# A change to a kernel

A Trainium2 kernel in raw Bass for eight cores. Each change is traced through the code before it is run; then its result is given, and at the end why.

## The inputs

From the reference program:

~~~python
D_MODEL = 1024
BATCH = 2
SEQ = 8192
DEPTH = 1
D_FF = 2816
D_CONV = D_MODEL
CONV_WIDTH = 31
HEAD_DIM = 64
N_HEADS = D_MODEL // HEAD_DIM
N_KV_HEADS = 4
GROUP = N_HEADS // N_KV_HEADS
WINDOW = 128
ROPE_THETA = 10000.0
EPS = 1e-6
LN_EPS = 1e-5
NEG_INF = -1e30
SPLITS = (D_CONV, D_CONV, N_HEADS * HEAD_DIM, N_KV_HEADS * HEAD_DIM, N_KV_HEADS * HEAD_DIM, D_MODEL, D_MODEL)
D_IN = sum(SPLITS)
kernel_name = "hybrid_macaron_conv_swa_gated_block"
def setup_inputs(seed: int = 0) -> dict:
    key = jax.random.key(seed)
    ks = jax.random.split(key, 24)
    f32 = jnp.float32
    def w(k, shape, fan_in):
        return jax.random.normal(k, shape, f32) * (fan_in ** -0.5)
    def gain(k, n):
        return 1.0 + 0.02 * jax.random.normal(k, (DEPTH, n), f32)
    def small(k, shape):
        return 0.02 * jax.random.normal(k, shape, f32)
    x = jax.random.normal(ks[0], (BATCH, SEQ, D_MODEL), f32)
    positions = jnp.broadcast_to(jnp.arange(SEQ, dtype=jnp.int32)[None, :], (BATCH, SEQ))
    return {
        "x": x,
        "positions": positions,
        "ffn1_norm": gain(ks[1], D_MODEL),
        "ffn1_w_gate": w(ks[2], (DEPTH, D_MODEL, D_FF), D_MODEL),
        "ffn1_w_up": w(ks[3], (DEPTH, D_MODEL, D_FF), D_MODEL),
        "ffn1_w_down": w(ks[4], (DEPTH, D_FF, D_MODEL), D_FF),
        "mix_norm": gain(ks[5], D_MODEL),
        "w_in": w(ks[6], (DEPTH, D_MODEL, D_IN), D_MODEL),
        "conv_dw_w": w(ks[7], (DEPTH, CONV_WIDTH, D_CONV), CONV_WIDTH),
        "conv_dw_b": small(ks[8], (DEPTH, D_CONV)),
        "conv_ln_g": gain(ks[9], D_CONV),
        "conv_ln_b": small(ks[10], (DEPTH, D_CONV)),
        "conv_w_proj": w(ks[11], (DEPTH, D_CONV, D_MODEL), D_CONV),
        "attn_sinks": 0.5 * jax.random.normal(ks[12], (DEPTH, N_HEADS), f32),
        "attn_w_o": w(ks[13], (DEPTH, N_HEADS * HEAD_DIM, D_MODEL), N_HEADS * HEAD_DIM),
        "gate_b": small(ks[14], (DEPTH, 2 * D_MODEL)),
        "w_out": w(ks[15], (DEPTH, D_MODEL, D_MODEL), D_MODEL),
        "ffn2_norm": gain(ks[16], D_MODEL),
        "ffn2_w_gate": w(ks[17], (DEPTH, D_MODEL, D_FF), D_MODEL),
        "ffn2_w_up": w(ks[18], (DEPTH, D_MODEL, D_FF), D_MODEL),
        "ffn2_w_down": w(ks[19], (DEPTH, D_FF, D_MODEL), D_FF),
        "final_norm": 1.0 + 0.02 * jax.random.normal(ks[20], (D_MODEL,), f32),
    }
~~~

## The kernel

This version passes the check below. Parts that the changes do not touch are left out, as marked.

~~~python
import numpy as np
import concourse.bass as bass
import concourse.mybir as mybir
from concourse.bass_utils import run_bass_kernel_spmd
from contextlib import ExitStack
F32, BF16, I32 = mybir.dt.float32, mybir.dt.bfloat16, mybir.dt.int32
AF = mybir.ActivationFunctionType
ALU = mybir.AluOpType
AX = mybir.AxisListType
D = 1024; DFF = 2816; NFC = 22; SEQ = 8192; BATCH = 2
TOK = 2048; HALO = 128; TL = TOK + HALO; NT = 512; NTILE = TOK // NT
CW = 31; EPS = 1e-6; LN_EPS = 1e-5
NEG = -1.0e30
RW = 28 + NT
PI = float(np.pi); TWO_PI = float(2 * np.pi)
NBLK = 78
H = -1
UNITS = 16
NW = 8
NTM = 7
ACC = {"n2": 0, "n3": "wo", "n4": 1}
NRR = 3
LAG = 3
SLOT = 1.0
MAIN, EVERY = (0, 1, 2, 3), (4, 5, 0, 1, 2, 3)
C_FFN1, C_MIX, C_FFN2, C_FIN, C_DWB, C_LNG, C_LNB, C_GBC, C_GBA = range(9)
FFNS = [(0, 0), (0, 1), (0, 2), (1, 0), (0, 3), (1, 1), (1, 2), (1, 3)]
JOIN = 4
NEXT3 = {(0, 2): 0, (0, 3): 1, (1, 1): 2}
HOLD = {(1, 2, 5): [(("gout", 3, 6), 0.0)], (1, 2, 6): [(("wo", 3, 6), 0.0)]}
def width(t):
    return HALO if t == H else NT
def ffn_before(f, t, n=1):
    i = FFNS.index((f, t)) - n
    return FFNS[i] if i >= 0 else None
def first_pass(key):
    return key[0] == "A" and key[1] < NFC or key[0] == "D" and key[1] < 16
def weight_pass(t, key):
    return 0 if t == H or t == 1 and first_pass(key) else t
COST = {
    "gu": (3.5, 0.6, 1.4, 0), "dn": (4.75, 0.65, 0.7, 1.3), "n1s": (0, 5.0, 0, 0), "n1": (1.7, 3.9, 0, 0), "n1x": (0, 0, 6.0, 0),
    "n2": (0.7, 3.9, 0, 0), "n2x": (0, 0, 6.0, 0), "n3": (0.7, 3.9, 0, 0), "n3x": (0, 0, 6.0, 0), "n4": (0.7, 3.9, 0, 0), "n4x": (0, 0, 6.0, 0),
    "tab": (0, 3.8, 5.0, 0), "kv": (7.8, 2.8, 2.8, 3.5), "q": (2.0, 0.6, 1.4, 1.3), "qend": (0.3, 0, 1.4, 1.3), "glu": (3.5, 0.6, 0.7, 0),
    "conv": (2.2, 0.65, 0.7, 2.6), "at": (1.3, 3.8, 3.8, 2.2), "lns": (1.4, 4.5, 0.7, 0), "lnb": (0, 0, 0.7, 0), "lna": (0, 1.5, 1.6, 1.3),
    "gin": (3.5, 1.4, 0, 0), "gout": (3.5, 0, 1.4, 1.3), "wo": (1.75, 0.65, 0.7, 1.3),
}
LEAD = 14.0
TURN = 15.0
class Stream:
    def __init__(self):
        self.items = []
    def __call__(self, step, *after):
        self.items.append((step, after))
# ... lines 54 to 115 left out
        both = (H, t) if t == 0 else (t,)
# ... lines 117 to 124 left out
        def at():
            nonlocal k
            s(("at", t, k), *([(("at", t, k - 1), SLOT)] if k else []))
            k += 1
# ... lines 129 to 178 left out
EARLY = [("A", k) for k in range(29, 52, 2)]
EARLY_AT = [("gu", 0, 0, b) for b in range(10, 22, 2)] + [("dn", 0, 0, dc) for dc in range(1, 7)]
def kept_at(key):
    return 1 if second_ffn(key) and (key[0] == "D" or key[1] % 2) else 0
def second_ffn(key):
    return key[0] == "A" and key[1] >= 56 or key[0] == "D" and key[1] >= 16
def from_f32(t, key):
    return t <= kept_at(key) and key not in EARLY
def unit(w):
    return w // UNITS, w % UNITS // 4, w % 4 // 2, w % 2
def groups(st):
    kind, t = st[0], st[-1]
    if kind in ("n1", "n2", "n3", "n4"):
# ... lines 192 to 239 left out
    kind, t = st[0], st[-1]
# ... lines 241 to 268 left out
    def __init__(self):
        self.slot, self.before, self.holder, self.until = {}, {}, {}, {}
    def give(self, name, choice, start, end):
        i = min(choice, key=lambda c: self.until.get(c, (-1, -1)))
        assert self.until.get(i, (-1, -1))[0] <= start, (name, choice, start, {c: (self.until[c], self.holder[c]) for c in choice})
        self.slot[name], self.before[name] = i, self.holder.get(i)
        self.holder[i], self.until[i] = name, (end, len(self.slot))
# ... lines 276 to 278 left out
        at = {st: i for i, st in enumerate(steps)}
        self.blocks, self.block_of, self.last_group, self.fetch, self.keep = [], {}, [], {}, {}
        first, last = [], []
# ... lines 282 to 304 left out
    def __init__(self, h, unit=1):
        self.h, self.unit, self.n, self.at = h, unit, 0, {}
    def mark(self, *name):
        self.n += self.unit
        self.at[name] = self.n
        return self.unit
    def of(self, *name):
        return self.at.get(name, 0)
class Ghost:
    def __getattr__(self, name):
        return self
    def __call__(self, *a, **k):
        return self
class Eng:
    def __init__(self, e):
        self.e, self.passed = e, {}
    def wait_ge(self, tally, value):
        if value > self.passed.get(tally, 0):
            self.e.wait_ge(tally.h, value)
            self.passed[tally] = value
def build_nc():
    nc = bass.Bass("TRN2", target_bir_lowering=False, dynamic_dma_scratch_size=4096)
    dt = nc.dram_tensor
    xT_d = dt("xT", [D, TL], F32, kind="ExternalInput").ap()
    pos_d = dt("pos", [128, TL], I32, kind="ExternalInput").ap()
    masks_d = dt("masks", [128, 2, 256], F32, kind="ExternalInput").ap()
    wall_d = dt("wall", [NBLK, 128, 2048], F32, kind="ExternalInput").ap()
    wd_d = dt("wd", [32, 128, 1408], F32, kind="ExternalInput").ap()
    w2_d = dt("w2", [4, 128, 2048], F32, kind="ExternalInput").ap()
    cols_d = dt("cols", [128, 9, 8], F32, kind="ExternalInput").ap()
    misc_d = dt("misc", [128, 32], F32, kind="ExternalInput").ap()
    ident_d = dt("ident", [128, 128], F32, kind="ExternalInput").ap()
    pswap_d = dt("pswap", [128, 128], F32, kind="ExternalInput").ap()
    outT_d = dt("outT", [D, TOK], F32, kind="ExternalOutput").ap()
    wac_d = dt("wac", [NBLK + 4, 128, 2048], BF16, kind="Internal").ap()
# ... lines 340 to 343 left out
    with ExitStack() as es:
        def sb(name, shape, dtype):
            return es.enter_context(nc.sbuf_tensor(name, shape, dtype))
        tallies = []
        def sem(name, unit=1):
            y = Tally(es.enter_context(nc.semaphore(name)), unit)
            tallies.append(y)
            return y
        def sems(name, n, unit=16):
            return [sem(f"{name}{i}", unit) for i in range(n)]
        X = [sb(f"X{i}", [128, 8, NT], F32) for i in range(3)]
# ... lines 355 to 363 left out
        V = sb("V", [128, 5, 256], BF16)
        uT = sb("uT", [128, 3, NT], BF16)
        RR = sb("RR", [128, NRR, 4, RW], BF16)
        ws = sb("ws", [128, NW, 2048], BF16)
        tm = sb("tm", [128, NTM, NT], F32)
        qb = sb("qb", [128, 3, NT], BF16)
        acc2 = sb("acc2", [128, 2, NT], F32)
        lnA = sb("lnA", [128, NT], F32)
        lnB = sb("lnB", [128, NT], F32)
        accM = sb("accM", [128, NT], F32)
        acch = lnA[:, 0:HALO]
        S = sb("S", [128, 3, 4, 260], F32)
        Pr = sb("Pr", [128, 2, 4, 256], BF16)
        PT = sb("PT", [128, 2, 1024], BF16)
        sm = sb("sm", [128, 4, 4, 4], F32)
        cos_t = sb("cos_t", [128, NT], F32)
        sin_t = sb("sin_t", [128, NT], F32)
        masks = sb("masks_sb", [128, 2, 256], BF16)
        ident = sb("ident_sb", [128, 128], BF16)
        pswap = sb("pswap_sb", [128, 128], BF16)
        ones = sb("ones_sb", [128, 128], BF16)
        onesf = sb("onesf_sb", [128, 128], F32)
        cols = sb("cols_sb", [128, 9, 8], F32)
        hcols = sb("hcols_sb", [128, 9, 8], F32)
        misc = sb("misc_sb", [128, 32], F32)
        sink8 = sb("sink8_sb", [128, 16], F32)
        sflat = S[:].rearrange("p a b c -> p (a b c)")
        Xh = sflat[:, 0:1024].rearrange("p (a b) -> p a b", a=8)
        cos_h, sin_h = sflat[:, 1024:1152], sflat[:, 1152:1280]
        Hh = RR[:].rearrange("p a b c -> p (a b c)")[:, 0:NFC * HALO].rearrange("p (a b) -> p a b", a=NFC)
        ps = [es.enter_context(nc.psum_tensor(f"ps{i}", [128, NT], F32)) for i in range(8)]
        def x_of(t):
            return Xh if t == H else X[t % 3][:]
        def xn_of(t, f=None):
            return xnh if t == H else xnM[:] if f is None or (f, t) == (0, 1) else xnF[:]
        def h_of(f, t):
            return Hh if t == H else Hb1 if (f, t) == (0, 1) else Hb[:]
        def cos_of(t):
            return cos_h if t == H else cos_t[:]
        def sin_of(t):
            return sin_h if t == H else sin_t[:]
        def acc_of(what, t):
            return acch if t == H else accM[:] if what == "wo" else acc2[:, FFNS.index((what, t)) % 2, :]
        def bank(*name):
            return ps[plan.banks.slot[name]]
        def tile(*name):
            return tm[:, plan.tm.slot[name], :]
        def block(t, key):
            s = ws[:, plan.ws.slot[plan.block_of[weight_pass(t, key), key]], :]
            if key[0] == "D":
                return s[:, 0:1408].rearrange("p (j c) -> p j c", j=11)
            if key[0] == "W":
                return s.rearrange("p (x g c) -> p x g c", x=2, g=4)
            return s.rearrange("p (k c) -> p k c", k=8)
        mm = sem("mm")
# ... lines 419 to 446 left out
        uk = sem("uk")
        cv = sem("cv")
        csq = sem("csq")
        ca = sem("ca")
        lm, lv, lr, lb = sem("lm"), sem("lv"), sem("lr"), sem("lb")
        ly, lz = sem("ly"), sem("lz")
        lt = sem("lt")
        lc = sem("lc")
        sk = sem("sk")
        mk, mx, nx, rc = sem("mk"), sem("mx"), sem("nx"), sem("rc")
        ex = sem("ex")
        pn = sem("pn")
        pt = sem("pt")
        ao = sem("ao")
        gg = sem("gg")
        gp_ = sem("gp")
        mg = sem("mg")
        def bank_free(name):
            k, r = name[0], name[1:]
            if k in ("n1", "n2", "n3", "n4"):
                return rt, rt.of("ln", *name)
            if k == "g":
# ... lines 469 to 477 left out
            if k == "v":
                return vk, vk.of(*r)
            if k == "gb":
                return gt, gt.of(*r)
            if k == "ga":
                return uk, uk.of(*r)
            if k == "cv":
                return cv, cv.of(*r)
            if k == "sc":
                return mk, mk.of(*r)
            if k == "tr":
                return pt, pt.of(*r)
            if k == "ov":
                return ao, ao.of(*r)
            if k == "p1":
                return lb, lb.of(*r)
            if k == "p2":
                return lv, lv.of(*r)
            if k in ("pgc", "pga"):
# ... lines 497 to 517 left out
        def landed(n):
            y = (wl if from_f32(*plan.blocks[n]) else wc)[plan.ws.slot[n]]
            return y, y.of(n)
        def source(key, copy):
            if key[0] == "D":
                return (wdc_d if copy else wd_d)[key[1]]
            if key[0] == "W":
                return wac_d[NBLK + key[1]] if copy else w2_d[key[1]]
            return (wac_d if copy else wall_d)[key[1]]
        def slot(n):
            s = ws[:, plan.ws.slot[n], :]
            return s[:, 0:1408] if plan.blocks[n][1][0] == "D" else s
        def slot_free(e, n):
            m = plan.ws.before[n]
            if m is not None:
                e.wait_ge(mm, mm.of(*plan.last_group[m]))
                y = wk[plan.ws.slot[m]]
                e.wait_ge(y, y.of(m))
        def pe_program(pe):
            mul = pe.e.matmul
            def begin(*name):
                before = plan.banks.before[name]
                if before is not None:
                    pe.wait_ge(*bank_free(before))
                return bank(*name)
            def weights(t, key):
                pe.wait_ge(*landed(plan.block_of[weight_pass(t, key), key]))
                return block(t, key)
            def project(name, t, key, sub, rhs, N, ready=None):
                w = weights(t, key)
                p = begin(*name)
                for c in range(8):
                    if ready:
                        ready(c)
                    m = mul(p[:, 0:N], lhsT=w[:, c, sub * 128:sub * 128 + 128], rhs=rhs[:, c, 0:N], start=c == 0, stop=c == 7)
                m.then_inc(mm.h, mm.mark(*name))
            for st in steps:
                kind, t = st[0], st[-1]
                if kind == "n1":
                    N = width(t)
# ... lines 558 to 563 left out
                elif kind in ("n2", "n3", "n4"):
                    N = width(t)
# ... lines 566 to 585 left out
                elif kind == "kv":
                    N = width(t)
# ... lines 588 to 601 left out
                elif kind in ("q", "qend"):
# ... lines 603 to 606 left out
                    if qc:
                        p = begin("qr", t, qc - 1)
                        pe.wait_ge(qc_, qc_.of("q", t, qc - 1))
                        mul(p[:, :], lhsT=pswap[:], rhs=qb[:, plan.qb.slot["q", t, qc - 1], :], start=True, stop=True).then_inc(mm.h, mm.mark("qr", t, qc - 1))
                elif kind == "glu":
# ... lines 612 to 614 left out
                elif kind == "conv":
                    t, cc = st[1:]
                    w = weights(t, ("W", cc // 2))
                    p = begin("cv", t, cc)
                    pe.wait_ge(rl[cc % NRR], rl[cc % NRR].of(t, cc, 3))
                    for j in range(8):
                        for g in range(4):
# ... lines 622 to 624 left out
                elif kind == "at":
                    t, k = st[1:]
                    w = t * UNITS + k
                    if k < UNITS:
                        _, bl, gp, ip = unit(w)
                        p = [begin("sc", w, e) for e in range(2)]
                        pe.wait_ge(rk, rk.of("k", t, gp))
                        if t and bl == 0:
                            pe.wait_ge(ck, ck.of("k", t))
                        elif bl == 0:
                            pe.wait_ge(rk, rk.of("k", H, gp))
                        pe.wait_ge(rk, rk.of("q", t, gp * 4 + 2 * ip + 1))
                        for ii in range(2):
                            for e in range(2):
                                m = mul(p[e][:, ii * 256:ii * 256 + 256], lhsT=qa[64 * e:64 * e + 64, gp * 4 + 2 * ip + ii, bl * 128:bl * 128 + 128],
                                        rhs=kT[64 * e:64 * e + 64, gp, bl * 128:bl * 128 + 256], start=True, stop=True)
                        m.then_inc(mm.h, mm.mark("sc", w))
                    if 3 <= k < UNITS + 3:
                        u = w - 3
                        p = begin("tr", u)[:].bitcast(BF16)
                        pe.wait_ge(pn, pn.of(u))
                        for kt in range(2):
                            for j in range(4):
                                c0 = (kt * 4 + j) * 128
                                m = pe.e.transpose(p[:, c0:c0 + 128], Pr[:, u % 2, j, kt * 128:kt * 128 + 128], ident[:])
                        m.then_inc(mm.h, mm.mark("tr", u))
                    if k >= 4:
                        u = w - 4
                        _, bl, gp, ip = unit(u)
                        p = begin("ov", u // 2) if ip == 0 else bank("ov", u // 2)
                        pe.wait_ge(pt, pt.of(u))
                        pe.wait_ge(vk, vk.of(t, bl))
                        for kt in range(2):
                            for e in range(2):
                                g = 2 * gp + e
                                m = mul(p[64 * e:64 * e + 64, ip * 256:ip * 256 + 256], lhsT=V[:, bl + kt, g * 64:g * 64 + 64],
                                        rhs=PT[:, u % 2, kt * 512 + e * 256:kt * 512 + e * 256 + 256], start=kt == 0, stop=kt == 1)
                        m.then_inc(mm.h, mm.mark("ov", u))
                elif kind == "lns":
                    p = begin("p1", t)
                    pe.wait_ge(ca, ca.of("q", t, 7))
                    mul(p[:, :], lhsT=onesf[:], rhs=lnA[:], start=True, stop=True).then_inc(mm.h, mm.mark("p1", t))
                    p = begin("p2", t)
                    mul(p[:, :], lhsT=onesf[:], rhs=lnB[:], start=True, stop=True).then_inc(mm.h, mm.mark("p2", t))
                elif kind == "gin":
                    t, dc = st[1:]
                    project(("pgc", t, dc), t, ("A", 36 + 2 * dc), 0, xnM, NT)
                    project(("pga", t, dc), t, ("A", 36 + 2 * dc), 1, xnM, NT)
                elif kind == "gout":
                    t, dc = st[1:]
                    project(("ppc", t, dc), t, ("A", 37 + 2 * dc), 0, cT(), NT, lambda c: pe.wait_ge(lc, lc.of(t, c)))
                    project(("ppa", t, dc), t, ("A", 37 + 2 * dc), 1, qa, NT, lambda c: pe.wait_ge(ao, ao.of((t * UNITS + UNITS) // 2 - 1)))
                elif kind == "wo":
                    t, dc = st[1:]
                    w = weights(t, ("A", 52 + dc // 2))
                    p = begin("wo", t, dc)
                    for c in range(8):
                        pe.wait_ge(mg, mg.of(t, c))
                        m = mul(p[:, :], lhsT=w[:, c, dc % 2 * 128:dc % 2 * 128 + 128], rhs=merged(c), start=c == 0, stop=c == 7)
                    m.then_inc(mm.h, mm.mark("wo", t, dc))
        def merged(c):
            return cvo[:, c, 256:512].bitcast(BF16)
        def cT():
            return cvo.bitcast(BF16)[:, :, 0:NT]
        def act_program(act):
            f_ = act.e.activation
            def fill_tile(*name):
                before = plan.tm.before[name]
                if before is not None:
                    act.wait_ge(*tile_free(before))
                return tile(*name)
            def square(src, N, first, name, ready):
                act.wait_ge(*ready)
                out = first if first is not None else fill_tile("sq", *name)
                f_(out=out[:, 0:N], in_=src, func=AF.Square).then_inc(sq.h, sq.mark(*name))
            act.e.dma_start(out=cols[:], in_=cols_d).then_inc(k_cols.h, k_cols.mark(0))
            for c in range(1, 8, 2):
                act.e.dma_start(out=X[0][:, c, :], in_=xT_d[128 * c:128 * c + 128, HALO:HALO + NT]).then_inc(xl[c].h, xl[c].mark(0, c))
            for st in steps:
                kind, t = st[0], st[-1]
                if kind == "n1s":
                    N = width(t)
# ... lines 707 to 724 left out
                elif kind == "gu":
                    f, t, b = st[1:]
                    N = width(t)
# ... lines 728 to 730 left out
                elif kind == "dn":
                    f, t, dc = st[1:]
                    N = width(t)
# ... lines 734 to 742 left out
                elif kind == "tab":
                    N = width(t)
                    act.wait_ge(tb, tb.of(t, 8))
                    f_(out=sin_of(t)[:, 0:N], in_=tile("tab", t, 2)[:, 0:N], func=AF.Sin, scale=misc[:, 1:2]).then_inc(ts.h, ts.mark("sin", t))
                    f_(out=cos_of(t)[:, 0:N], in_=tile("tab", t, 3)[:, 0:N], func=AF.Sin, scale=-1.0, bias=misc[:, 4:5]).then_inc(ts.h, ts.mark("cos", t))
                elif kind == "kv":
                    N = width(t)
                    for gp in range(2):
                        act.wait_ge(mm, mm.of("k", t, gp))
                        before = plan.qb.before["k", t, gp]
                        if before is not None:
                            act.wait_ge(mm, mm.of(before[0] + "r", *before[1:]))
                        f_(out=qb[:, plan.qb.slot["k", t, gp], 0:N], in_=bank("k", t, gp)[:, 0:N], func=AF.Copy).then_inc(qc_.h, qc_.mark("k", t, gp))
                    for bl in range(N // 128):
                        act.wait_ge(mm, mm.of("v", t, bl))
                        s = 0 if t == H else 1 + bl
                        if s == 4 and t:
                            act.wait_ge(ck, ck.of("v", t))
                        f_(out=V[:, s, :], in_=bank("v", t, bl)[:, 0:256], func=AF.Copy).then_inc(vk.h, vk.mark(t, bl))
                elif kind == "q":
                    t, qc = st[1:]
                    act.wait_ge(mm, mm.of("q", t, qc))
                    before = plan.qb.before["q", t, qc]
                    if before is not None:
                        act.wait_ge(mm, mm.of(before[0] + "r", *before[1:]))
                    f_(out=qb[:, plan.qb.slot["q", t, qc], :], in_=bank("q", t, qc)[:, :], func=AF.Copy).then_inc(qc_.h, qc_.mark("q", t, qc))
                elif kind == "glu":
                    t, cc = st[1:]
                    N = width(t)
                    act.wait_ge(mm, mm.of("gb", t, cc))
                    out = fill_tile("glu", t, cc)
                    f_(out=out[:, 0:N], in_=bank("gb", t, cc)[:, 0:N], func=AF.Tanh, scale=0.5).then_inc(gt.h, gt.mark(t, cc))
                elif kind == "conv":
                    t, cc = st[1:]
                    act.wait_ge(cv, cv.of(t, cc))
                    out = lnB[:] if cc == 0 else fill_tile("sq", "conv", t, cc)
                    if cc == 0 and t:
                        act.wait_ge(ly, ly.of("scale", t - 1, 7))
                    f_(out=out, in_=cvo[:, cc, :], func=AF.Square).then_inc(csq.h, csq.mark(t, cc))
                elif kind == "at":
                    t, k = st[1:]
                    w = t * UNITS + k
                    if 1 <= k <= UNITS:
                        u = w - 1
                        act.wait_ge(nx, nx.of(u))
                        for h in range(4):
                            f_(out=S[:, u % 3, h, 0:257], in_=S[:, u % 3, h, 0:257], func=AF.Exp, scale=0.125, bias=sm[:, u % 4, 1, h:h + 1],
                               accum_out=sm[:, u % 4, 2, h:h + 1]).then_inc(ex.h, ex.mark(u, h))
                    if 3 <= k < UNITS + 3:
                        u = w - 3
                        act.wait_ge(mm, mm.of("tr", u))
                        if u >= 2:
                            act.wait_ge(mm, mm.of("ov", u - 2))
                        f_(out=PT[:, u % 2, :], in_=bank("tr", u)[:].bitcast(BF16), func=AF.Copy).then_inc(pt.h, pt.mark(u))
                elif kind == "lns":
                    act.wait_ge(mm, mm.of("p1", t))
                    out = fill_tile("lns", t)
                    f_(out=out, in_=bank("p1", t)[:, :], func=AF.Square, scale=1.0 / D).then_inc(lm.h, lm.mark(t))
                    act.wait_ge(lv, lv.of(t))
                    f_(out=out, in_=out, func=AF.Ln, bias=misc[:, 3:4]).then_inc(lr.h, lr.mark("ln", t))
                    act.wait_ge(lr, lr.of("ln", t))
                    f_(out=lnB[:], in_=out, func=AF.Exp, scale=-0.5).then_inc(lr.h, lr.mark("exp", t))
                elif kind == "lna" and 1 <= st[2] <= 8:
                    t, cc = st[1], st[2] - 1
                    y = cvo[:, cc, :]
                    act.wait_ge(lz, lz.of(t, cc))
                    f_(out=y, in_=y, func=AF.Identity, scale=hcols[:, C_LNG, cc:cc + 1], bias=hcols[:, C_LNB, cc:cc + 1]).then_inc(lt.h, lt.mark("affine", t, cc))
                    out = fill_tile("lna", t, cc)
                    act.wait_ge(lt, lt.of("affine", t, cc))
                    f_(out=out, in_=y, func=AF.Tanh).then_inc(lt.h, lt.mark("tanh", t, cc))
                elif kind == "gin":
                    t, dc = st[1:]
                    for x, y, col in (("pgc", "gc", C_GBC), ("pga", "ga", C_GBA)):
                        act.wait_ge(mm, mm.of(x, t, dc))
                        out = fill_tile(y, t, dc)
                        f_(out=out, in_=bank(x, t, dc)[:, :], func=AF.Tanh, scale=0.5, bias=hcols[:, col, dc:dc + 1]).then_inc(gg.h, gg.mark(x, t, dc))
        def dve_program(dve):
            stt, tt, tsc, cp = dve.e.scalar_tensor_tensor, dve.e.tensor_tensor, dve.e.tensor_scalar, dve.e.tensor_copy
            def fill_tile(*name):
                before = plan.tm.before[name]
                if before is not None:
                    dve.wait_ge(*tile_free(before))
                return tile(*name)
            def rotary(what, t, i, N):
                dve.wait_ge(ts, ts.of("cos", t))
                dve.wait_ge(mm, mm.of(what + "r", t, i))
                a = fill_tile("r1", what, t, i)
                tt(out=a[:, 0:N], in0=bank(what, t, i)[:, 0:N], in1=cos_of(t)[:, 0:N], op=ALU.mult).then_inc(r1.h, r1.mark(what, t, i))
                b = fill_tile("r2", what, t, i)
                tt(out=b[:, 0:N], in0=bank(what + "r", t, i)[:, 0:N], in1=sin_of(t)[:, 0:N], op=ALU.mult).then_inc(r2.h, r2.mark(what, t, i))
            dve.e.memset(ones[:], 1.0).then_inc(fill.h, fill.mark("ones"))
            dve.e.memset(onesf[:], 1.0).then_inc(fill.h, fill.mark("onesf"))
            dve.wait_ge(k_cols, k_cols.of(0))
            tsc(out=hcols[:], in0=cols[:], scalar1=0.5, scalar2=None, op0=ALU.mult).then_inc(fill.h, fill.mark("hcols"))
            dve.wait_ge(k_misc, k_misc.of(0))
            tsc(out=sink8[:], in0=misc[:, 16:32], scalar1=8.0, scalar2=None, op0=ALU.mult).then_inc(fill.h, fill.mark("sink"))
            for st in steps:
                kind, t = st[0], st[-1]
# ... lines 841 to 875 left out
                elif kind == "tab":
                    N = width(t)
# ... lines 878 to 886 left out
                    dve.wait_ge(tb, tb.of(t, 2))
                    cp(out=r, in_=i).then_inc(tb.h, tb.mark(t, 3))
                    dve.wait_ge(tb, tb.of(t, 3))
                    stt(out=r, in0=r, scalar=-TWO_PI, in1=a, op0=ALU.mult, op1=ALU.add).then_inc(tb.h, tb.mark(t, 4))
                    dve.wait_ge(tb, tb.of(t, 4))
                    tsc(out=w, in0=r, scalar1=PI, scalar2=-TWO_PI, op0=ALU.is_gt, op1=ALU.mult).then_inc(tb.h, tb.mark(t, 5))
                    dve.wait_ge(tb, tb.of(t, 5))
                    tt(out=r, in0=r, in1=w, op=ALU.add).then_inc(tb.h, tb.mark(t, 6))
                    dve.wait_ge(tb, tb.of(t, 6))
                    tsc(out=r, in0=r, scalar1=-PI, scalar2=PI, op0=ALU.max, op1=ALU.min).then_inc(tb.h, tb.mark(t, 7))
                    dve.wait_ge(tb, tb.of(t, 7))
                    stt(out=w, in0=r, scalar=-1.0, in1=r, op0=ALU.mult, op1=ALU.max).then_inc(tb.h, tb.mark(t, 8))
                elif kind == "kv":
                    for gp in range(2):
# ... lines 901 to 905 left out
                elif kind == "glu":
                    t, cc = st[1:]
                    N = width(t)
# ... lines 909 to 912 left out
                    dve.wait_ge(ul[i % 3], ul[i % 3].of(i - 3))
                    stt(out=out, in0=tile("glu", t, cc)[:, 0:N], scalar=1.0, in1=bank("ga", t, cc)[:, 0:N], op0=ALU.add, op1=ALU.mult).then_inc(uk.h, uk.mark(t, cc))
                elif kind == "conv":
                    t, cc = st[1:]
                    dve.wait_ge(mm, mm.of("cv", t, cc))
                    tsc(out=cvo[:, cc, :], in0=bank("cv", t, cc)[:, :], scalar1=0.5, scalar2=cols[:, C_DWB, cc:cc + 1], op0=ALU.mult,
                        op1=ALU.add).then_inc(cv.h, cv.mark(t, cc))
                elif kind == "at":
                    t, k = st[1:]
                    w = t * UNITS + k
                    if 2 <= k < UNITS + 2:
                        u = w - 2
                        dve.wait_ge(ex, ex.of(u, 3))
                        dve.e.reciprocal(out=sm[:, u % 4, 3, :], in_=sm[:, u % 4, 2, :]).then_inc(rc.h, rc.mark(u))
                    if k < UNITS:
                        bl = unit(w)[1]
                        var = 1 if t == 0 and bl == 0 else 0
                        dve.wait_ge(k_masks, k_masks.of(0))
                        dve.wait_ge(mm, mm.of("sc", w))
                        if w >= 3:
                            dve.wait_ge(pn, pn.of(w - 3))
                        for e in range(2):
                            tt(out=S[:, w % 3, 2 * e:2 * e + 2, 0:256], in0=bank("sc", w, e)[:, :].rearrange("p (h k) -> p h k", h=2),
                               in1=masks[:, var:var + 1, :].to_broadcast([128, 2, 256]), op=ALU.add).then_inc(mk.h, mk.mark(w, e))
                        dve.wait_ge(mk, mk.of(w, 1))
                        dve.wait_ge(sk, sk.of(w))
                        dve.e.tensor_reduce(out=sm[:, w % 4, 0, :], in_=S[:, w % 3, :, 0:257], axis=AX.X, op=ALU.max).then_inc(mx.h, mx.mark(w))
                        dve.wait_ge(mx, mx.of(w))
                        tsc(out=sm[:, w % 4, 1, :], in0=sm[:, w % 4, 0, :], scalar1=-0.125, scalar2=None, op0=ALU.mult).then_inc(nx.h, nx.mark(w))
                    if k >= 4 and k % 2:
                        u = w - 4
                        _, bl, gp, ip = unit(u)
                        dve.wait_ge(mm, mm.of("ov", u))
                        cp(out=qa[:, gp * 4:gp * 4 + 4, bl * 128:bl * 128 + 128],
                           in_=bank("ov", u // 2)[:, :].rearrange("p (i q) -> p i q", i=4)).then_inc(ao.h, ao.mark(u // 2))
                elif kind == "lns":
                    y = tile("lns", t)
                    dve.wait_ge(mm, mm.of("p2", t))
                    dve.wait_ge(lm, lm.of(t))
                    stt(out=y, in0=bank("p2", t)[:, :], scalar=1.0 / D, in1=y, op0=ALU.mult, op1=ALU.subtract).then_inc(lv.h, lv.mark(t))
                elif kind == "lnb":
                    dve.wait_ge(lr, lr.of("exp", t))
                    stt(out=lnA[:], in0=bank("p1", t)[:, :], scalar=-1.0 / D, in1=lnB[:], op0=ALU.mult, op1=ALU.mult).then_inc(lb.h, lb.mark(t))
                elif kind == "lna":
                    t, i = st[1:]
                    if i < 8:
                        dve.wait_ge(lr, lr.of("exp", t))
                        tt(out=cvo[:, i, :], in0=cvo[:, i, :], in1=lnB[:], op=ALU.mult).then_inc(ly.h, ly.mark("scale", t, i))
                    if i >= 2:
                        cc = i - 2
                        dve.wait_ge(lt, lt.of("tanh", t, cc))
                        stt(out=cT()[:, cc, :], in0=tile("lna", t, cc), scalar=1.0, in1=cvo[:, cc, :], op0=ALU.add, op1=ALU.mult).then_inc(lc.h, lc.mark(t, cc))
                elif kind == "gout":
                    t, dc = st[1:]
                    for x, p, y in (("pgc", "ppc", "gc"), ("pga", "ppa", "ga")):
                        dve.wait_ge(gg, gg.of(x, t, dc))
                        dve.wait_ge(mm, mm.of(p, t, dc))
                        z = tile(y, t, dc)
                        stt(out=z, in0=z, scalar=1.0, in1=bank(p, t, dc)[:, :], op0=ALU.add, op1=ALU.mult).then_inc(gp_.h, gp_.mark(p, t, dc))
        def pool_program(pool):
            tt = pool.e.tensor_tensor
            for i, st in enumerate(steps):
# ... lines 975 to 994 left out
                if kind in ("dn", "wo") and st[-1]:
# ... lines 996 to 998 left out
                    pool.wait_ge(ak, ak.of(*st[:-1], st[-1] - 1))
                    tt(out=a[:, 0:N], in0=a[:, 0:N], in1=tile("sq", *st)[:, 0:N], op=ALU.add).then_inc(ak.h, ak.mark(*st))
                elif kind == "kv":
                    N = width(t)
                    if t > 0:
                        pool.wait_ge(mm, mm.of("ov", t * UNITS - 1))
                        pool.e.tensor_copy(out=kT[:, :, 0:128], in_=kT[:, :, NT:NT + 128]).then_inc(ck.h, ck.mark("k", t))
                        pool.e.tensor_copy(out=V[:, 0, :], in_=V[:, 4, :]).then_inc(ck.h, ck.mark("v", t))
                    for gp in range(2):
                        pool.wait_ge(r2, r2.of("k", t, gp))
                        pool.wait_ge(ck, ck.of("k", t))
                        out = kT[:, gp, 0:128] if t == H else kT[:, gp, 128:640]
                        tt(out=out, in0=tile("r1", "k", t, gp)[:, 0:N], in1=tile("r2", "k", t, gp)[:, 0:N], op=ALU.add).then_inc(rk.h, rk.mark("k", t, gp))
                elif kind in ("q", "qend"):
                    qc = 7 if kind == "qend" else st[2] - 1
                    t = st[1]
                    if qc >= 0:
                        pool.wait_ge(r2, r2.of("q", t, qc))
                        pool.wait_ge(mm, mm.of("ppa", t - 1, 7) if t else mm.of("dn", 0, 1, 7))
                        tt(out=qa[:, qc, :], in0=tile("r1", "q", t, qc), in1=tile("r2", "q", t, qc), op=ALU.add).then_inc(rk.h, rk.mark("q", t, qc))
                elif kind == "conv":
                    t, cc = st[1:]
                    if cc:
                        pool.wait_ge(cv, cv.of(t, cc))
                        if cc == 1:
                            if t == 0:
                                pool.wait_ge(xnk, xnk.of("n2", H, 7))
                            tt(out=lnA[:], in0=cvo[:, 0, :], in1=cvo[:, 1, :], op=ALU.add).then_inc(ca.h, ca.mark("s", t, cc))
                        else:
                            pool.wait_ge(ca, ca.of("q", t, cc - 1))
                            tt(out=lnA[:], in0=lnA[:], in1=cvo[:, cc, :], op=ALU.add).then_inc(ca.h, ca.mark("s", t, cc))
                        pool.wait_ge(csq, csq.of(t, cc))
                        tt(out=lnB[:], in0=lnB[:], in1=tile("sq", "conv", t, cc), op=ALU.add).then_inc(ca.h, ca.mark("q", t, cc))
                elif kind == "at":
                    t, k = st[1:]
                    w = t * UNITS + k
                    if k < UNITS:
                        pool.wait_ge(fill, fill.of("sink"))
                        pool.wait_ge(r2, r2.of("k", H, 1))
                        if w >= 3:
                            pool.wait_ge(pn, pn.of(w - 3))
                        so = w % 4 * 4
                        pool.e.tensor_copy(out=S[:, w % 3, :, 256:257], in_=sink8[:, so:so + 4].rearrange("p (h k) -> p h k", k=1)).then_inc(sk.h, sk.mark(w))
                    if 2 <= k < UNITS + 2:
                        u = w - 2
                        pool.wait_ge(rc, rc.of(u))
                        if u >= 2:
                            pool.wait_ge(mm, mm.of("tr", u - 2))
                        tt(out=Pr[:, u % 2, :, :], in0=S[:, u % 3, :, 0:256], in1=sm[:, u % 4, 3, :].rearrange("p (h k) -> p h k", k=1).to_broadcast([128, 4, 256]),
                           op=ALU.mult).then_inc(pn.h, pn.mark(u))
                elif kind == "lna" and st[2] < 8:
                    t, cc = st[1:]
                    y = cvo[:, cc, :]
                    pool.wait_ge(lb, lb.of(t))
                    pool.wait_ge(ly, ly.of("scale", t, cc))
                    tt(out=y, in0=y, in1=lnA[:], op=ALU.add).then_inc(lz.h, lz.mark(t, cc))
                elif kind == "gout":
                    t, dc = st[1:]
                    pool.wait_ge(gp_, gp_.of("ppa", t, dc))
                    pool.wait_ge(lc, lc.of(t, 7))
                    tt(out=merged(dc), in0=tile("gc", t, dc), in1=tile("ga", t, dc), op=ALU.add).then_inc(mg.h, mg.mark(t, dc))
        def sp_program(sp):
            dma = sp.e.dma_start
# ... lines 1062 to 1142 left out
    def rot(wh):
        n = wh.shape[1] // 64
        return wh.reshape(D, n, 2, 32)[:, :, ::-1, :].reshape(D, n * 64)
    def qchunk(w, qc):
        gp, i = qc // 4, qc % 4
        h0, h1 = 4 * (2 * gp) + i, 4 * (2 * gp + 1) + i
        return np.concatenate([w[:, h0 * 64:(h0 + 1) * 64], w[:, h1 * 64:(h1 + 1) * 64]], axis=1)
    blocks = []
    def ffn_blocks(wg, wu):
        for b in range(NFC):
            blocks.append(np.concatenate([wg[:, 128 * b:128 * b + 128], wu[:, 128 * b:128 * b + 128]], axis=1))
# ... lines 1154 to 1206 left out
                misc[:, 16 + gp * 8 + (i // 2) * 4 + e * 2 + i % 2] = sinks[4 * (2 * gp + e) + i]
    ident = np.eye(128, dtype=f)
    pswap = np.zeros((128, 128), f)
    mm = np.arange(128)
    pswap[np.where((mm % 64) < 32, mm + 32, mm - 32), mm] = 1.0
    return dict(wall=wall, wd=wd, cols=cols, w2=w2, misc=misc, ident=ident, pswap=pswap)
def _masks(first):
    q = np.arange(128)[:, None]
    s = np.arange(128)[None, :]
    cur = np.where(s <= q, 0.0, NEG).astype(np.float32)
    prev = np.where(s > q, 0.0, NEG).astype(np.float32)
    none = np.full((128, 128), NEG, np.float32) if first else prev
    m = np.stack([np.concatenate([prev, cur], axis=1), np.concatenate([none, cur], axis=1)], axis=1)
    return np.ascontiguousarray(m)
_NC_CACHE = {}
def kernel(**inputs):
    x = np.asarray(inputs["x"], np.float32)
    positions = np.asarray(inputs["positions"], np.int32)
    shared = _pack_shared(inputs)
    in_maps = []
    for c in range(8):
        b, ch = c // 4, c % 4
        t0 = ch * TOK
        xs = np.zeros((TL, D), np.float32)
        ps_ = np.zeros((TL,), np.int32)
        if ch == 0:
            xs[HALO:] = x[b, 0:TOK]
            ps_[HALO:] = positions[b, 0:TOK]
        else:
            xs[:] = x[b, t0 - HALO:t0 + TOK]
            ps_[:] = positions[b, t0 - HALO:t0 + TOK]
        m = dict(shared)
        m["xT"] = np.ascontiguousarray(xs.T)
        m["pos"] = np.ascontiguousarray(np.broadcast_to(ps_[None, :], (128, TL)))
        m["masks"] = _masks(ch == 0)
        in_maps.append(m)
    nc = build_nc()
    res = run_bass_kernel_spmd(nc, in_maps, core_ids=list(range(8)))
    out = np.empty((BATCH, SEQ, D), np.float32)
    for c in range(8):
        b, ch = c // 4, c % 4
        out[b, ch * TOK:(ch + 1) * TOK, :] = np.asarray(res.results[c]["outT"]).T
    return out
~~~

## The check

Each version is built for the chip and then run in the instruction-level simulator with its race detector on. The run must end, and the outputs must be finite and agree with the reference within bounds. A version can fail by a data race, a semaphore race, a deadlock, NaN or inf, wrong values, a read of memory that it has not written, or a refusal by the build. The simulator fills memory that was never written with NaN and refuses most reads of bytes that still belong to an earlier tile.

## Change 1, to the kernel above

~~~diff
--- before.py
+++ after.py
@@ -41,7 +41,7 @@
     "gu": (3.5, 0.6, 1.4, 0), "dn": (4.75, 0.65, 0.7, 1.3), "n1s": (0, 5.0, 0, 0), "n1": (1.7, 3.9, 0, 0), "n1x": (0, 0, 6.0, 0),
     "n2": (0.7, 3.9, 0, 0), "n2x": (0, 0, 6.0, 0), "n3": (0.7, 3.9, 0, 0), "n3x": (0, 0, 6.0, 0), "n4": (0.7, 3.9, 0, 0), "n4x": (0, 0, 6.0, 0),
     "tab": (0, 3.8, 5.0, 0), "kv": (7.8, 2.8, 2.8, 3.5), "q": (2.0, 0.6, 1.4, 1.3), "qend": (0.3, 0, 1.4, 1.3), "glu": (3.5, 0.6, 0.7, 0),
-    "conv": (2.2, 0.65, 0.7, 2.6), "at": (1.3, 3.8, 3.8, 2.2), "lns": (1.4, 4.5, 0.7, 0), "lnb": (0, 0, 0.7, 0), "lna": (0, 1.5, 1.6, 1.3),
+    "conv": (2.2, 0.65, 0.7, 2.6), "at": (1.1, 2.3, 3.4, 2.2), "lns": (1.4, 4.5, 0.7, 0), "lnb": (0, 0, 0.7, 0), "lna": (0, 1.5, 1.6, 1.3),
     "gin": (3.5, 1.4, 0, 0), "gout": (3.5, 0, 1.4, 1.3), "wo": (1.75, 0.65, 0.7, 1.3),
 }
 LEAD = 14.0
@@ -327,7 +327,7 @@
     dt = nc.dram_tensor
     xT_d = dt("xT", [D, TL], F32, kind="ExternalInput").ap()
     pos_d = dt("pos", [128, TL], I32, kind="ExternalInput").ap()
-    masks_d = dt("masks", [128, 2, 256], F32, kind="ExternalInput").ap()
+    masks_d = dt("masks", [128, 4, 128], F32, kind="ExternalInput").ap()
     wall_d = dt("wall", [NBLK, 128, 2048], F32, kind="ExternalInput").ap()
     wd_d = dt("wd", [32, 128, 1408], F32, kind="ExternalInput").ap()
     w2_d = dt("w2", [4, 128, 2048], F32, kind="ExternalInput").ap()
@@ -372,13 +372,13 @@
         lnB = sb("lnB", [128, NT], F32)
         accM = sb("accM", [128, NT], F32)
         acch = lnA[:, 0:HALO]
-        S = sb("S", [128, 3, 4, 260], F32)
-        Pr = sb("Pr", [128, 2, 4, 256], BF16)
-        PT = sb("PT", [128, 2, 1024], BF16)
+        S = sb("S", [128, 3, 4, 132], F32)
+        Pr = sb("Pr", [128, 2, 4, 128], BF16)
+        PT = sb("PT", [128, 2, 2, 512], BF16)
         sm = sb("sm", [128, 4, 4, 4], F32)
         cos_t = sb("cos_t", [128, NT], F32)
         sin_t = sb("sin_t", [128, NT], F32)
-        masks = sb("masks_sb", [128, 2, 256], BF16)
+        masks = sb("masks_sb", [128, 4, 128], BF16)
         ident = sb("ident_sb", [128, 128], BF16)
         pswap = sb("pswap_sb", [128, 128], BF16)
         ones = sb("ones_sb", [128, 128], BF16)
@@ -391,7 +391,11 @@
         Xh = sflat[:, 0:1024].rearrange("p (a b) -> p a b", a=8)
         cos_h, sin_h = sflat[:, 1024:1152], sflat[:, 1152:1280]
         Hh = RR[:].rearrange("p a b c -> p (a b c)")[:, 0:NFC * HALO].rearrange("p (a b) -> p a b", a=NFC)
-        ps = [es.enter_context(nc.psum_tensor(f"ps{i}", [128, NT], F32)) for i in range(8)]
+        psA = [es.enter_context(nc.psum_tensor(f"ps{i}", [128, NT], F32)) for i in range(4)]
+        psB = es.enter_context(nc.psum_tensor("psb", [128, 2, NT], F32))
+        psC = [es.enter_context(nc.psum_tensor(f"ps{i}", [128, NT], F32)) for i in (6, 7)]
+        ps = psA + [psB[:, 0, :], psB[:, 1, :]] + psC
+        joint = psB[:].rearrange("p e (i k) -> p (e i) k", i=2)
         def x_of(t):
             return Xh if t == H else X[t % 3][:]
         def xn_of(t, f=None):
@@ -453,10 +457,10 @@
         lt = sem("lt")
         lc = sem("lc")
         sk = sem("sk")
-        mk, mx, nx, rc = sem("mk"), sem("mx"), sem("nx"), sem("rc")
+        mc, mk, mx, nx, rc = sem("mc"), sem("mk"), sem("mx"), sem("nx"), sem("rc")
         ex = sem("ex")
         pn = sem("pn")
-        pt = sem("pt")
+        pt, pf, pp = sem("pt"), sem("pf"), sem("pp")
         ao = sem("ao")
         gg = sem("gg")
         gp_ = sem("gp")
@@ -484,7 +488,7 @@
             if k == "cv":
                 return cv, cv.of(*r)
             if k == "sc":
-                return mk, mk.of(*r)
+                return mk, mk.of(r[0])
             if k == "tr":
                 return pt, pt.of(*r)
             if k == "ov":
@@ -642,23 +646,23 @@
                     if 3 <= k < UNITS + 3:
                         u = w - 3
                         p = begin("tr", u)[:].bitcast(BF16)
+                        pe.wait_ge(pf, pf.of(u - 1))
                         pe.wait_ge(pn, pn.of(u))
-                        for kt in range(2):
-                            for j in range(4):
-                                c0 = (kt * 4 + j) * 128
-                                m = pe.e.transpose(p[:, c0:c0 + 128], Pr[:, u % 2, j, kt * 128:kt * 128 + 128], ident[:])
+                        for j in range(4):
+                            m = pe.e.transpose(p[:, j * 128:j * 128 + 128], Pr[:, u % 2, j, :], ident[:])
                         m.then_inc(mm.h, mm.mark("tr", u))
                     if k >= 4:
                         u = w - 4
                         _, bl, gp, ip = unit(u)
                         p = begin("ov", u // 2) if ip == 0 else bank("ov", u // 2)
+                        pe.wait_ge(pp, pp.of(u))
                         pe.wait_ge(pt, pt.of(u))
                         pe.wait_ge(vk, vk.of(t, bl))
                         for kt in range(2):
                             for e in range(2):
                                 g = 2 * gp + e
                                 m = mul(p[64 * e:64 * e + 64, ip * 256:ip * 256 + 256], lhsT=V[:, bl + kt, g * 64:g * 64 + 64],
-                                        rhs=PT[:, u % 2, kt * 512 + e * 256:kt * 512 + e * 256 + 256], start=kt == 0, stop=kt == 1)
+                                        rhs=PT[:, u % 2, kt, e * 256:e * 256 + 256], start=kt == 0, stop=kt == 1)
                         m.then_inc(mm.h, mm.mark("ov", u))
                 elif kind == "lns":
                     p = begin("p1", t)
@@ -786,14 +790,14 @@
                         u = w - 1
                         act.wait_ge(nx, nx.of(u))
                         for h in range(4):
-                            f_(out=S[:, u % 3, h, 0:257], in_=S[:, u % 3, h, 0:257], func=AF.Exp, scale=0.125, bias=sm[:, u % 4, 1, h:h + 1],
+                            f_(out=S[:, u % 3, h, 0:129], in_=S[:, u % 3, h, 0:129], func=AF.Exp, scale=0.125, bias=sm[:, u % 4, 1, h:h + 1],
                                accum_out=sm[:, u % 4, 2, h:h + 1]).then_inc(ex.h, ex.mark(u, h))
                     if 3 <= k < UNITS + 3:
                         u = w - 3
                         act.wait_ge(mm, mm.of("tr", u))
                         if u >= 2:
                             act.wait_ge(mm, mm.of("ov", u - 2))
-                        f_(out=PT[:, u % 2, :], in_=bank("tr", u)[:].bitcast(BF16), func=AF.Copy).then_inc(pt.h, pt.mark(u))
+                        f_(out=PT[:, u % 2, 0, :], in_=bank("tr", u)[:].bitcast(BF16)[:, 0:512], func=AF.Copy).then_inc(pf.h, pf.mark(u))
                 elif kind == "lns":
                     act.wait_ge(mm, mm.of("p1", t))
                     out = fill_tile("lns", t)
@@ -926,19 +930,31 @@
                         dve.e.reciprocal(out=sm[:, u % 4, 3, :], in_=sm[:, u % 4, 2, :]).then_inc(rc.h, rc.mark(u))
                     if k < UNITS:
                         bl = unit(w)[1]
-                        var = 1 if t == 0 and bl == 0 else 0
+                        out = S[:, w % 3, :, 0:128]
                         dve.wait_ge(k_masks, k_masks.of(0))
                         dve.wait_ge(mm, mm.of("sc", w))
                         if w >= 3:
                             dve.wait_ge(pn, pn.of(w - 3))
-                        for e in range(2):
-                            tt(out=S[:, w % 3, 2 * e:2 * e + 2, 0:256], in0=bank("sc", w, e)[:, :].rearrange("p (h k) -> p h k", h=2),
-                               in1=masks[:, var:var + 1, :].to_broadcast([128, 2, 256]), op=ALU.add).then_inc(mk.h, mk.mark(w, e))
-                        dve.wait_ge(mk, mk.of(w, 1))
+                        if t == 0 and bl == 0:
+                            m = tt(out=out, in0=joint[:, :, 0:128], in1=masks[:, 0:1, :].to_broadcast([128, 4, 128]), op=ALU.add)
+                        else:
+                            m = cp(out=out, in_=joint[:, :, 0:128])
+                        m.then_inc(mc.h, mc.mark(w))
+                        dve.wait_ge(mc, mc.of(w))
+                        dve.e.copy_predicated(out=out, mask=masks[:, 1:2, :].bitcast(mybir.dt.int16).to_broadcast([128, 4, 128]),
+                                              data=joint[:, :, 128:256]).then_inc(mk.h, mk.mark(w))
+                        dve.wait_ge(mk, mk.of(w))
                         dve.wait_ge(sk, sk.of(w))
-                        dve.e.tensor_reduce(out=sm[:, w % 4, 0, :], in_=S[:, w % 3, :, 0:257], axis=AX.X, op=ALU.max).then_inc(mx.h, mx.mark(w))
+                        dve.e.tensor_reduce(out=sm[:, w % 4, 0, :], in_=S[:, w % 3, :, 0:129], axis=AX.X, op=ALU.max).then_inc(mx.h, mx.mark(w))
                         dve.wait_ge(mx, mx.of(w))
                         tsc(out=sm[:, w % 4, 1, :], in0=sm[:, w % 4, 0, :], scalar1=-0.125, scalar2=None, op0=ALU.mult).then_inc(nx.h, nx.mark(w))
+                    if 3 <= k < UNITS + 3:
+                        u = w - 3
+                        dve.wait_ge(mm, mm.of("tr", u))
+                        if u >= 2:
+                            dve.wait_ge(mm, mm.of("ov", u - 2))
+                        tt(out=PT[:, u % 2, 1, :].rearrange("p (h q) -> p h q", h=4), in0=bank("tr", u)[:].bitcast(BF16)[:, 0:512].rearrange("p (h q) -> p h q", h=4),
+                           in1=masks[:, 2:3, :].to_broadcast([128, 4, 128]), op=ALU.mult).then_inc(pt.h, pt.mark(u))
                     if k >= 4 and k % 2:
                         u = w - 4
                         _, bl, gp, ip = unit(u)
@@ -1038,14 +1054,19 @@
                         if w >= 3:
                             pool.wait_ge(pn, pn.of(w - 3))
                         so = w % 4 * 4
-                        pool.e.tensor_copy(out=S[:, w % 3, :, 256:257], in_=sink8[:, so:so + 4].rearrange("p (h k) -> p h k", k=1)).then_inc(sk.h, sk.mark(w))
+                        pool.e.tensor_copy(out=S[:, w % 3, :, 128:129], in_=sink8[:, so:so + 4].rearrange("p (h k) -> p h k", k=1)).then_inc(sk.h, sk.mark(w))
                     if 2 <= k < UNITS + 2:
                         u = w - 2
                         pool.wait_ge(rc, rc.of(u))
                         if u >= 2:
                             pool.wait_ge(mm, mm.of("tr", u - 2))
-                        tt(out=Pr[:, u % 2, :, :], in0=S[:, u % 3, :, 0:256], in1=sm[:, u % 4, 3, :].rearrange("p (h k) -> p h k", k=1).to_broadcast([128, 4, 256]),
+                        tt(out=Pr[:, u % 2, :, :], in0=S[:, u % 3, :, 0:128], in1=sm[:, u % 4, 3, :].rearrange("p (h k) -> p h k", k=1).to_broadcast([128, 4, 128]),
                            op=ALU.mult).then_inc(pn.h, pn.mark(u))
+                    if 3 <= k < UNITS + 3:
+                        u = w - 3
+                        y = PT[:, u % 2, 0, :].rearrange("p (h q) -> p h q", h=4)
+                        pool.wait_ge(pf, pf.of(u))
+                        tt(out=y, in0=y, in1=masks[:, 3:4, :].to_broadcast([128, 4, 128]), op=ALU.mult).then_inc(pp.h, pp.mark(u))
                 elif kind == "lna" and st[2] < 8:
                     t, cc = st[1:]
                     y = cvo[:, cc, :]
@@ -1213,10 +1234,10 @@
 def _masks(first):
     q = np.arange(128)[:, None]
     s = np.arange(128)[None, :]
-    cur = np.where(s <= q, 0.0, NEG).astype(np.float32)
-    prev = np.where(s > q, 0.0, NEG).astype(np.float32)
-    none = np.full((128, 128), NEG, np.float32) if first else prev
-    m = np.stack([np.concatenate([prev, cur], axis=1), np.concatenate([none, cur], axis=1)], axis=1)
+    cur = (s <= q).astype(np.float32)
+    prev = (s > q).astype(np.float32)
+    none = np.full((128, 128), NEG if first else 0.0, np.float32)
+    m = np.stack([none, cur, cur.T, prev.T], axis=1)
     return np.ascontiguousarray(m)
 _NC_CACHE = {}
 def kernel(**inputs):
~~~

### Trace

**Step 1. The diff, in order.**
- `COST["at"]` changes, so the scheduler's inputs change.
- `masks_d` and `masks_sb` become `[128, 4, 128]`.
- `S` becomes `[128,3,4,132]`, `Pr` `[128,2,4,128]`, `PT` `[128,2,2,512]`.
- Banks 4 and 5 become one tensor `psB`; `ps` mixes tensors and APs; `joint` views both banks.
- New semaphores are `mc`, `pf`, `pp`.
- `bank_free("sc")` uses `mk.of(r[0])`.
- PE: four transposes instead of eight, a wait on `pf(u-1)`, and a wait on `pp(u)` before `ov`.
- ACT: exp over 129 columns; the copy of the `tr` bank goes to `PT[...,0,:]` and marks `pf`.
- DVE: copy or add, then `copy_predicated`, a reduce over 129, and a new multiply from the `tr` bank into `PT[...,1,:]`, which marks `pt`.
- Pool: sink at column 128, narrower `Pr`, and an in-place multiply of `PT[...,0,:]`, which marks `pp`.
- `_masks` returns none, cur, cur.T, prev.T.

**Step 2. Is the folding right?** The old masks allow previous key s if s > q and current key s if s <= q, so exactly one of the two is live for each (q, s). DVE writes previous scores, then `copy_predicated` puts in current ones where `masks[:,1]` is 1.0, which is 0x3F80 as int16 and nonzero. For q=0, s=0 is current and 1..127 previous; for q=127 all are current. On the first core at `t == 0 and bl == 0`, NEG is added to previous scores and exp gives 0. The 129-column sum includes the sink once. The arithmetic holds.

**Step 3. Do heads and transposes line up?** `joint` merges e (step 512) and i (step 256) into four heads of step 256, index 2e+i, the same as the old `2 * e:2 * e + 2`. The transpose of head j lands at `p[:, j*128...]`, rows s, columns q: 512 bf16 columns, 1024 bytes of a 2 KiB bank. `cur.T[s,q]` is 1 for s <= q and feeds kt=1, which uses `V[:, bl + 1]`; `prev.T` feeds kt=0. The slice `e * 256` matches. Closed.

**Step 4. Does the smaller `S` break its aliases?** 3·4·132 = 1584 floats, above 1280. A slot is now 528 floats: `Xh` covers slot 0 and most of slot 1; `cos_h` and `sin_h` lie in slots 1 and 2. At w=1, head 3 writes 924..1051, touching `cos_h`. The halo rotaries read it; sc(1) follows `rk.of("k", t, gp)`, which Pool marks after the halo keys, themselves behind `r2`. Pool's sink writes wait `r2.of("k", H, 1)` at every w. Slot reuse waits `pn(w-3)`. Closed by those lines.

**Step 5. Are the operands legal?** The add and the predicated copy each have one PSUM tensor input, and the other inputs are in SBUF at partition 0. Reading several banks in one instruction is allowed on trn2. Pool touches only SBUF. PSUM still totals 4+2+2 = 8 banks. The Trainium skill does not say what mask dtype `copy_predicated` wants; nothing printed speaks against int16.

**Step 6. Is `joint` the bank that PE wrote?** PE writes `bank("sc", w, e)`; DVE reads `psB` whatever the plan chose. The choice for `sc` is in a left-out part (`groups`, `schedule`), so it stays open and carries no verdict.

**Step 7. Is `S` ordered between the two DVE writes and its readers?** `mc(w)` is waited before `copy_predicated`, `mk(w)` and `sk(w)` before the reduce, `mx` before the multiply, and `nx` before ACT's exp. PE's sc(w+1) waits `mk(w)` if its banks last held sc(w); `mk` follows both DVE reads. Closed.

**Step 8. Can the new waits form a cycle?** At k=5 in tile 0 (w=5), PE does sc(5), tr(2) after `pf(1)` and `pn(2)`, and ov(1) after `pp(1)` and `pt(1)`; all of those belong to step 4. ACT does exp(4), then copies tr(2) after ov(0), a step 4 event. DVE does mask(5), then tr(2). Pool does Pr(3) after `rc(3)`, which is DVE step 5, then PT(2) after `pf(2)`, ACT step 5. At k=3, `pf.of(-1)` is 0. At k=19 only ov(15) remains. No cycle.

**Step 9. Is `PT` safe?** ACT and DVE each wait ov(u-2) before writing slot u%2, into disjoint halves. Pool's in-place multiply waits `pf(u)`. PE waits `pp` and `pt`. Pool and DVE read `masks`; DVE waits `k_masks`, and Pool's chain `pf`, tr, `pn`, `rc` follows a DVE instruction after that wait. Closed.

**Step 10. Who reads the `tr` bank, and in what order?** ACT:
`act.wait_ge(mm, mm.of("tr", u))`, ov(u-2), then Copy from `bank("tr", u)`, marking `pf`.
DVE:
`dve.wait_ge(mm, mm.of("tr", u))`, ov(u-2), then `tt(... in0=bank("tr", u) ...)`, marking `pt`.
Both start from the same event and read the same 512 columns on all 128 partitions. Does something else order them? For u=2 at k=5, DVE's earlier waits that lead back to ACT are `ex(3,3)`, marked by ACT at k=4 before its own tr(1) copy. sc(5), `pn(2)` and `sk(5)` do not follow ACT's tr(2) copy, and DVE never waits `pf(2)`. In the other direction ACT waits `nx(4)`, DVE step 4, before DVE's tr(2) read, and never waits `pt(2)`. At u=0 and u=15 the picture is the same. Nothing orders the two reads.

The Trainium skill's PSUM page says ScalarE and VectorE on one bank × quadrant at once raise a collision, reads against reads included, with wrong data returned. The old code had one reader, ACT. Elsewhere the printed code separates two readers of a bank: `k` is read by DVE only after `kr`, which for q chunks is shown to follow `qc_`; `p1` is read by DVE after `lr`. A plain byte-race detector would not object to two reads, so the finding depends on the bank rule being checked.

**Step 11. Does PE reuse the `tr` bank safely?** `bank_free("tr")` still gives only `pt`, DVE's mark. The added `pf(u-1)` covers a following tr. If tr(15) is followed in its bank by another kind, only `pt(15)` is waited there, unless PE has already passed `pp(15)` for ov(15). The order of holders is in left-out parts, so this is only a possible second race.

**Step 12. Weighing.** Values, aliases, shapes and waits close. The one fault seen in printed lines is the unordered ACT and DVE reading of one `tr` bank in all 64 units, met first at u=0. The possible reuse race of step 11 points to the same class. The forecast is a PSUM bank conflict, with a pass left if only byte overlaps with a write are checked.

Verdict before the run: it fails with a data race (chance of passing: 42 in 100).

### Result

The version failed with a data race.

~~~text
PsumBankConflict: PSUM bank conflict (core 0): DVE READ(ps6) and the earlier Activation READ(ps6) both use PSUM bank 6, partitions 0-31, and nothing orders them: the earlier instruction is Activation instruction #192 and engine DVE is only synchronized with Activation instructions through #187.
Prior Instruction I-11447 : ACT Activation out=[dt.bfloat16@PT_set:[[2048, 128], [1, 512]]] in=[dt.bfloat16@ps6_set:[[1024, 128], [1, 512]], 0, 1, 0] func=ActivationFunctionType.Copy  update:S[pf]++1
Current Instruction I-13825 : DVE TensorTensor out=[dt.bfloat16@PT_set+512:[[2048, 128], [1, 512]]] in=[dt.bfloat16@ps6_set:[[1024, 128], [1, 512]], dt.bfloat16@masks_sb_set+256:[[512, 128], [0, 4], [1, 128]]] op=AluOpType.mult  update:S[pt]++1
~~~

## Trying a fix

Step 10 found this fault: ps6 holds a tr bank, Activation #192 is the Copy marking pf, and DVE, synchronized only through #187, reads it in the multiply marking pt. As long as ACT and DVE both read this bank, a repair must order both reads; DVE waiting for pf(u) also makes bank_free's pt(u) cover both readers, closing step 11's possible race.

~~~diff
--- before.py
+++ after.py
@@ -952,4 +952,5 @@
                         u = w - 3
                         dve.wait_ge(mm, mm.of("tr", u))
+                        dve.wait_ge(pf, pf.of(u))
                         if u >= 2:
                             dve.wait_ge(mm, mm.of("ov", u - 2))
~~~

The DVE read of the tr bank now starts after the ACT copy has completed, and pt(u) follows both reads. The new wait closes no cycle seen in printed lines: ACT's copy in step k needs tr(u) of that step and nx of DVE step k-1. What remains is a hidden fault: whether the plan really places sc in banks 4 and 5, or the int16 mask of the predicated copy. Both look likely to hold, so a pass is expected. Chance of passing: 87 in 100.

The patched version passed the check.

The run confirms that the added wait removes the conflict and that no deadlock or other fault follows; the patched version was not run on a chip. The patch cures the fault: DVE's read starts only after ACT's has completed. It gives up the overlap of these two reads, which the bank rule forbids, and keeps the whole change. With `pt(u)` now following `pf(u)`, `pe.wait_ge(pf, pf.of(u - 1))` looks redundant.

## Why change 1 failed

The deciding rule is that two engines may not use one PSUM bank and quadrant at once, even when both only read. The message supplies the checker's form: same bank, same partitions, unordered. The Trainium skill's PSUM page says such reads mostly get wrong data, so on a chip the results could be wrong whenever they overlap. Before the change ACT was the bank's only reader, and `pt` was its own mark.

The trace in hindsight. Step 10 decided it, and the run of change 1 confirms that two reads count.

Two side remarks are incomplete and one is false, none touching the cause. Step 2, "On the first core": `_masks(ch == 0)` with `c % 4` gives NEG on cores 0 and 4. Step 8, "At k=19 only ov(15) remains": DVE's copy into `qa` under `if k >= 4 and k % 2` remains too. Step 10 names only `ex(3,3)` as leading back to ACT, but PE issues tr(2) after `pf(1)`, so DVE's wait for tr(2) also leads back to ACT's tr(1) copy; the two reads of tr(2) stay unordered all the same.

Step 4 closes the `S` aliases although the readers of `Xh` are left out. Steps 6 and 11 rest on the left-out bank plan. The run of the patched version found no fault from step 6, and the build took the int16 mask of step 5. The possible reuse race of step 11 cannot occur in the patched version, since `pt` follows `pf`.

To carry over. When a change gives a PSUM bank a second reader on another engine in the same 32-partition quadrant, look for a wait that orders the two reads, even if neither writes, and check that the bank's release implies both are done.
